# A change to a kernel

A Trainium2 kernel in Tile. Each change is traced through the code before it is run; then its result is given, and at the end why.

## The inputs

From the reference program:

~~~python
D_MODEL = 1024
BATCH = 1
SEQ = 2048
DEPTH = 1
CHUNK = 64
N_MEM = 256
D_MIX = D_MODEL
D_RNN = D_MIX // 2
D_ATT = D_MIX - D_RNN
N_RNN_BLOCKS = 8
RNN_BLOCK = D_RNN // N_RNN_BLOCKS
CONV_WIDTH = 4
RG_LRU_C = 8.0
N_ATT_HEADS = 8
ATT_HEAD_DIM = D_ATT // N_ATT_HEADS
LEFT_CHUNKS = 8
BAND = (LEFT_CHUNKS + 1) * CHUNK
REL_CLIP = 128
N_XHEADS = 4
XHEAD_DIM = D_MODEL // N_XHEADS
N_GROUPS = 4
EXPERTS_PER_GROUP = 8
N_EXPERTS = N_GROUPS * EXPERTS_PER_GROUP
TOP_K = 2
D_EXPERT = D_MODEL // 2
MOE_BLOCK = 128
D_IN_PROJ = 2 * D_RNN + 3 * D_ATT
EPS = 1e-6
NEG_INF = -1e30
kernel_name = 'hymba_style_streaming_hybrid_block'
~~~

The reference program's inputs, by name, type and shape:

~~~text
x: float32 [1, 2048, 1024]
mem: float32 [1, 256, 1024]
ln1_w: float32 [1, 1024]
w_in: float32 [1, 1024, 2560]
conv_w: float32 [1, 4, 512]
conv_b: float32 [1, 512]
rnn_wa: float32 [1, 8, 64, 64]
rnn_ba: float32 [1, 512]
rnn_wx: float32 [1, 8, 64, 64]
rnn_bx: float32 [1, 512]
rnn_lambda: float32 [1, 512]
rel_bias: float32 [1, 8, 257]
gn_rnn_w: float32 [1, 512]
gn_att_w: float32 [1, 512]
w_out: float32 [1, 1024, 1024]
ln2_w: float32 [1, 1024]
mem_norm_w: float32 [1024]
xq_w: float32 [1, 1024, 1024]
xk_w: float32 [1, 1024, 1024]
xv_w: float32 [1, 1024, 1024]
xo_w: float32 [1, 1024, 1024]
ln3_w: float32 [1, 1024]
router_group_w: float32 [1, 1024, 4]
router_group_b: float32 [1, 4]
router_expert_w: float32 [1, 4, 1024, 8]
router_expert_b: float32 [1, 4, 8]
expert_gate_w: float32 [1, 32, 1024, 512]
expert_up_w: float32 [1, 32, 1024, 512]
expert_down_w: float32 [1, 32, 512, 1024]
final_norm_w: float32 [1024]
~~~

## The kernel

This version passes the check below. Parts that the changes do not touch are left out, as marked.

~~~python
from contextlib import ExitStack
import numpy as np
import concourse.bass as bass
import concourse.tile as tile
from concourse import mybir
from concourse.bass import ds, MemoryType
from concourse.masks import make_identity
F32 = mybir.dt.float32
F32R = mybir.dt.float32r
BF16 = mybir.dt.bfloat16
I32 = mybir.dt.int32
U32 = mybir.dt.uint32
# ... lines 13 to 15 left out
ET = mybir.EngineType
PSUM = MemoryType.PSUM
DRAM = MemoryType.DRAM
P = 128
S = 2048
D = 1024
KC = D // P
TB = 512
NTB = S // TB
NT = S // P
# ... lines 26 to 28 left out
NE = 32
DE = 512
CAP = 2560
# ... lines 32 to 35 left out
PV = dict(ln1=(0, 8), ln2=(8, 8), memw=(16, 8), gn=(24, 8), convw=(32, 16), convb=(48, 4),
          ba=(52, 4), bx=(56, 4), lam=(60, 4), ln3=(64, 8))
NPV = 72
def f32(ap):
    return ap.bitcast(F32)
class K:
    def __init__(self, tc, a, out, dbg=None):
        self.tc, self.nc, self.a, self.out, self.dbg = tc, tc.nc, a, out, dbg or {}
    def mm3(self, ps, lh, ll, rh, rl, start, stop):
        mm = self.nc.tensor.matmul
        mm(ps, lh, rh, start=start, stop=False)
        mm(ps, lh, rl, start=False, stop=False)
        mm(ps, ll, rh, start=False, stop=stop)
# ... lines 49 to 57 left out
    def consts(self, cp, dp):
# ... lines 59 to 74 left out
        self.h3_d = dp.tile([S + P, D], F32, name="h3_d")
        self.acc_d = dp.tile([S + P, D], F32, name="acc_d")
        self.tab_d = dp.tile([NE * CAP, 2], I32, name="tab_d")
        self.lst_d = dp.tile([1, 2 * 64], I32, name="lst_d")
    def col(self, name, i):
        o, _ = PV[name]
# ... lines 81 to 94 left out
    def split_w(self, raw, shape, eng="mix", pool=None, lo=None):
        nc = self.nc
        wt = (pool or self.pw).tile([P, 2] + shape, F32R, name="w_hl", tag="w")
# ... lines 98 to 124 left out
    def make_h(self, t, rbs):
        nc, a = self.nc, self.a
        for k in range(KC):
            xt = self.pt2.tile([P, TB], F32, name="xt", tag="t2")
# ... lines 129 to 135 left out
    def memory_side(self, pm, between):
# ... lines 137 to 140 left out
        def load(nm, m):
            w = self.php.tile([P, KC, P], F32, name="wkv", tag="t4")
            nc.sync.dma_start(out=w, in_=a[nm][m])
            return w
        raw = []
# ... lines 146 to 151 left out
        rows = []
# ... lines 153 to 173 left out
        for nm in ("xk", "xv"):
# ... lines 175 to 177 left out
            for m in range(KC):
                if nm == "xk" and m == 0:
                    raw.pop(0)
                    wt = wt0
                else:
                    w = raw.pop(0) if raw else load(nm, m)
                    wt = [self.split_w(w[:, 4 * q:4 * q + 4], [4, P], pool=self.pmw) for q in range(2)]
# ... lines 185 to 199 left out
    def fold(self, kv):
# ... lines 201 to 204 left out
        def load():
            for nm in ("xqT", "xo"):
                for h in range(4):
                    raw = []
                    for k in range(2):
                        w = self.php.tile([P, D], F32, name="wqo", tag="t4")
                        nc.sync.dma_start(out=w, in_=a[nm][h, :, k])
                        raw.append(w)
                    for n in range(2):
                        yield [self.split_w(w[:, n * TB:(n + 1) * TB], [TB], pool=self.pmw, lo=eng)
                               for w, eng in zip(raw, (nc.vector, nc.gpsimd))]
# ... lines 216 to 222 left out
        nxt = [next(loads)]
# ... lines 224 to 285 left out
    def load_w(self, c, g):
        nc = self.nc
        wt = self.pw.tile([P, 2, KC, P], F32R, name="w_hl", tag="w")
        for q in range(2):
            ks = slice(4 * q, 4 * q + 4)
            w = self.pt2.tile([P, 4, P], F32, name="w_raw", tag="t2")
# ... lines 292 to 313 left out
    def step(self, c, t, st, wts, gh, gl, fill, h):
# ... lines 315 to 318 left out
        def run(g):
            r = None
            for r in self.proj(wts[g], h):
                fill(cnt[0])
                cnt[0] += 1
            return r
# ... lines 325 to 345 left out
        for gi in range(2):
            pg = self.psM.tile([P, TB], F32, name="pg", tag="m")
# ... lines 348 to 397 left out
    def attention(self, c, t, st, bias):
# ... lines 399 to 404 left out
        live = {}
# ... lines 406 to 418 left out
        def scores(hd, j):
# ... lines 420 to 433 left out
            nm = self.sm.tile([P, 1], F32, name="nm")
            nc.vector.tensor_scalar_mul(nm, mx, -1.0)
            ls = self.sm.tile([P, 1], F32, name="ls")
            nc.scalar.activation(pr[:, 0:n], pr[:, 0:n], AF.Exp, bias=nm, accum_out=ls)
# ... lines 438 to 441 left out
        def transp(hd, j):
            pr = live.pop((hd, j))
            if j % 2 == 0:
                live["P", hd, j // 2] = self.r2.tile([P, 2, 10, P], F32R, name="PT")
# ... lines 446 to 452 left out
            src = ptp[:, 0:n].rearrange("p (b q) -> p b q", q=P)
            nc.scalar.copy(PT[:, 0, s0:s0 + nb], src)
            nc.vector.tensor_sub(PT[:, 1, s0:s0 + nb], src, f32(PT[:, 0, s0:s0 + nb]))
        def out(hd, pr):
# ... lines 457 to 459 left out
            todo = []
            for u in (4, 3, 2, 1, 0, 5):
# ... lines 462 to 465 left out
                for l in range(2):
                    if u == 0:
                        todo.append((pav[:, 0], lh, PT[:, l, 0]))
                    elif u == 5:
                        todo.append((pav[:, 1], lh, PT[:, l, 9]))
                    else:
                        todo.append((pav, lh, PT[:, l, u:u + 5:4]))
            for ii, (o, lh, rh) in enumerate(todo):
                nc.tensor.matmul(o, lh, rh, start=(ii == 0), stop=(ii == len(todo) - 1))
            own = slice(64 * hd, 64 * hd + 64)
            oth = slice(64 - 64 * hd, 128 - 64 * hd)
            tmp = self.r2.tile([P, 2, P], F32, name="avt")
            nc.scalar.copy(tmp[own], pav[oth])
            nc.vector.tensor_add(ya[own, 2 * pr * P:(2 * pr + 2) * P].rearrange("p (b q) -> p b q", q=P), pav[own], tmp[own])
        def done():
            nc.gpsimd.dma_start(out=self.yT[t][:, 4 + c], in_=ya)
            self.acc_sq(1, t, c, ya)
        units = [(hd, j) for hd in range(2) for j in range(4)]
        slots = [[] for _ in range(13)]
        for i, (hd, j) in enumerate(units):
            slots[i].append(lambda hd=hd, j=j: scores(hd, j))
            slots[i + 3].append(lambda hd=hd, j=j: transp(hd, j))
            if j % 2 == 1:
                slots[i + 5].append(lambda hd=hd, j=j: out(hd, j // 2))
        slots[0].append(vprep)
        slots[12].append(done)
        return slots
    def acc_sq(self, grp, t, c, y):
        nc = self.nc
        d = self.q2_d[grp][t]
        sq = self.pt2.tile([P, TB], F32, name="sq", tag="t2")
        nc.gpsimd.tensor_tensor(sq, y, y, op=ALU.mult)
        if c > 0:
            pq = self.pt2.tile([P, TB], F32, name="sqp", tag="t2")
            nc.sync.dma_start(out=pq, in_=d)
            nc.gpsimd.tensor_tensor(sq, sq, pq, op=ALU.add)
        nc.gpsimd.dma_start(out=d, in_=sq)
    def wout_load(self, k):
        nc = self.nc
        w = self.php.tile([P, D], F32, name="wo_raw", tag="t4")
        nc.sync.dma_start(out=w, in_=self.a["w_out"][:, k])
        if k < 5:
            wt = self.pw.tile([P, 2, D], F32R, name="w_hl", tag="w")
            nc.scalar.copy(wt[:, 0], w)
            nc.gpsimd.tensor_tensor(wt[:, 1], w, f32(wt[:, 0]), op=ALU.subtract)
            self.wo.append((wt[:, 0], wt[:, 1]))
        else:
            th = self.php.tile([P, D], F32R, name="wo_h", tag="t4")
            tl = self.php.tile([P, D], F32R, name="wo_l", tag="t4")
            nc.scalar.copy(th, w)
            nc.vector.tensor_sub(tl, w, f32(th))
            self.wo.append((th, tl))
    def mix_load(self, ht):
        nc = self.nc
        t, hf = divmod(ht, 2)
        cs = slice(256 * hf, 256 * hf + 256)
        q = self.pt2.tile([P, 2, 256], F32, name="q2l", tag="t2")
        ys = []
        for grp in range(2):
            nc.sync.dma_start(out=q[:, grp], in_=self.q2_d[grp][t][:, cs])
            yt = self.php.tile([P, 4, 256], F32, name="yt", tag="t4")
            nc.sync.dma_start(out=yt, in_=self.yT[t][:, 4 * grp:4 * grp + 4, cs])
            ys.append(yt)
# ... lines 529 to 532 left out
        return ys, self.rstd(self.sm, pss, 512, 4, "r1")
    def mix(self, ld):
        nc = self.nc
        ys, r = ld
# ... lines 537 to 541 left out
        for g in range(KC):
            y = ys[g // 4][:, g % 4]
            nc.vector.scalar_tensor_tensor(y, y, self.col("gn", g), rv[:, g // 4], op0=ALU.mult, op1=ALU.mult)
            m = self.pt2.tile([P, 2, 256], F32R, name="mix", tag="t2")
            nc.scalar.copy(m[:, 0], y)
            nc.vector.tensor_sub(m[:, 1], y, f32(m[:, 0]))
            out.append(m)
        return out
    def out_tile(self, it, mx, fill=None):
        nc = self.nc
        i = it % 2
        xr = self.php.tile([P, D], F32, name="xrow", tag="t4")
        nc.sync.dma_start(out=xr, in_=self.a["x"][it * P:(it + 1) * P])
        tok = slice(i * P, (i + 1) * P)
        ss = self.sm.tile([P, 2], F32, name="ss1")
        for n in range(2):
            cs = slice(n * TB, (n + 1) * TB)
            if fill is None:
# ... lines 560 to 562 left out
            o = pool.tile([P, TB], F32, name="po", tag=tag)
            for k in range(KC):
                self.mm3(o, mx[k][:, 0, tok], mx[k][:, 1, tok], self.wo[k][0][:, cs], self.wo[k][1][:, cs],
                         k == 0, k == KC - 1)
                if fill is not None and k % 4 == 3:
                    fill()
            nc.vector.tensor_add(xr[:, cs], xr[:, cs], o)
            ins = nc.scalar.activation(o, xr[:, cs], AF.Square, accum_out=ss[:, n:n + 1])
# ... lines 571 to 573 left out
    def front(self, ctx2, after_attention):
        nc, tc, a = self.nc, self.tc, self.a
        with ExitStack() as ctx:
            E = ctx.enter_context
            self.sm = E(tc.tile_pool(name="f_sm", bufs=4))
            self.pt2 = E(tc.tile_pool(name="f_t2", bufs=21))
            self.php = E(tc.tile_pool(name="f_t4", bufs=12))
            self.pw = E(tc.tile_pool(name="f_w", bufs=5))
            self.psA = E(tc.tile_pool(name="f_psA", bufs=2, space=PSUM))
            self.psM = E(tc.tile_pool(name="f_psM", bufs=2, space=PSUM))
# ... lines 584 to 589 left out
            self.pmw = mem.enter_context(tc.tile_pool(name="f_memw", bufs=7, side="right"))
            self.psF = mem.enter_context(tc.tile_pool(name="f_psF", bufs=4, space=PSUM))
            wts, pre, mk = [], [], None
            def between(m):
# ... lines 594 to 596 left out
                elif m > 3:
                    pre.append(next(mk))
            kv = self.memory_side(pm, between)
            fold = self.fold(kv)
            slots = [[] for _ in range(20)]
            def first(i):
                for _ in range(6):
                    next(fold, None)
                if i == 5:
                    for _ in fold:
                        pass
                    mem.close()
                    self.psS = E(tc.tile_pool(name="f_psS", bufs=1, space=PSUM))
                    self.psT = E(tc.tile_pool(name="f_psT", bufs=1, space=PSUM))
                    self.r2 = R("r_2", 2)
                    self.r3 = R("r_3", 3)
                    self.r4 = R("r_4", 4)
            slots[:6] = [[lambda i=i: first(i)] for i in range(6)]
# ... lines 615 to 625 left out
            for c in range(NC4):
# ... lines 627 to 630 left out
                for t in range(NTB):
                    h = self.load_h(t) if c else pre + list(mk)
                    if c == 0 and t + 1 < NTB:
# ... lines 634 to 636 left out
                        for i in range(6, 10):
                            slots[i].append(lambda: pre.append(next(mk)))
                    if (c, t) == (1, 1):
                        slots[6].append(self.table_init)
                    if t == 0 and c:
                        slots[2].append(lambda c=c, w=wts: w.append(self.load_w(c, 4)))
                    if t == NTB - 1:
                        for k in range(4):
                            slots[2 + 2 * k].append((lambda k=k: nxt_w.append(self.load_w(c + 1, k))) if c + 1 < NC4
                                                    else (lambda k=k: self.wout_load(k)))
                        slots[5].append((lambda: nxt_g.append(gates(c + 1))) if c + 1 < NC4
                                        else (lambda: lds.append(self.mix_load(0))))
# ... lines 649 to 651 left out
                    self.step(c, t, st, wts, gts[0], gts[1], fill, h)
                    if t == 0:
                        for hd in range(2):
                            bt = self.r2.tile([P, 640], F32, name="bias")
                            nc.sync.dma_start(out=bt, in_=a["band"][2 * c + hd])
                            bias.append(bt)
                    new = self.attention(c, t, st, bias)
                    late = slots[10:]
                    slots = new + [[] for _ in range(10)]
                    for i, l in enumerate(late):
# ... lines 662 to 667 left out
            def fill2():
                if flat:
                    for f in flat.pop(0):
                        f()
            mx = self.mix(lds.pop(0))
# ... lines 673 to 675 left out
            for ht in range(8):
                if ht + 1 < 8:
                    lds.append(self.mix_load(ht + 1))
                for i in range(2):
                    it = 2 * ht + i
                    ins = self.out_tile(it, mx, fill2 if it < 4 else None)
                    if i == 0 and ht + 1 < 8:
                        nxt = self.mix(lds.pop(0))
                    if it == 3:
                        while flat:
# ... lines 686 to 688 left out
                    if it > 3:
                        with tc.issue_after(ins.ins if hasattr(ins, "ins") else ins):
                            next(load_A, None)
                mx = nxt
            for _ in load_A:
                pass
    def route_consts(self, cp):
# ... lines 696 to 700 left out
        nc.gpsimd.iota(self.rowbase, pattern=[[CAP, NE]], base=0, channel_multiplier=0,
# ... lines 702 to 711 left out
        self.run = cp.tile([P, NE], BF16, name="run")
        nc.vector.memset(self.run, 0.0)
# ... lines 714 to 719 left out
    def phase2(self):
        nc, tc, a = self.nc, self.tc, self.a
        with ExitStack() as ctx:
            p1 = ctx.enter_context(tc.tile_pool(name="p2_1", bufs=1, reuse_waits="tile"))
            p2 = ctx.enter_context(tc.tile_pool(name="p2_2", bufs=2, reuse_waits="tile"))
            p4 = ctx.enter_context(tc.tile_pool(name="p2_4", bufs=15, reuse_waits="tile"))
# ... lines 726 to 731 left out
            def load_VO():
                for k in range(KC):
                    vt = p1.tile([P, 2, D], F32R, name=f"vo{k}")
                    nc.sync.dma_start(out=f32(vt[:, 1]), in_=self.VO_d[:, k])
                    VO.append(vt)
            ln3 = p1.tile([P, D], F32, name="ln3")
            nc.sync.dma_start(out=ln3, in_=a["ln3"])
            rs2 = self.rstd(p1, self.ss2, D, NT, "rs2")
            T4 = lambda name, shape, dt=F32: p4.tile([P] + shape, dt, name=name, tag="t4")
            def transp_split(src, hi, lo, qs=(0, 1)):
                for q in qs:
                    pt = psT.tile([P, 4, P], F32, name="pt")
                    for k in range(4):
                        nc.tensor.transpose(pt[:, k], src[:, (4 * q + k) * P:(4 * q + k + 1) * P], self.ident)
                    nc.scalar.copy(hi[:, 4 * q:4 * q + 4], pt)
                    if lo is not None:
# ... lines 748 to 759 left out
            def stage_s(i, s, n):
                xh, xl = s["xT"]
                r = rs2[:, i:i + 1]
                if n == 0:
                    s["pr"] = T4("pr", [4, NMEM])
                    for nm in ("mx", "nm", "ls", "rl"):
                        s[nm] = p2.tile([P, 4], F32, name=nm, tag=nm)
                sc = psC.tile([P, 2, NMEM], F32, name="sc")
                pr = s["pr"]
                mx, nm, ls, rl = (s[n_] for n_ in ("mx", "nm", "ls", "rl"))
                hs = slice(2 * n, 2 * n + 2)
                for k in range(KC):
                    self.mm3(sc, xh[:, k], xl[:, k], At[k][:, 0, hs], At[k][:, 1, hs], k == 0, k == KC - 1)
                nc.vector.tensor_reduce(mx[:, hs], sc, axis=AX.X, op=ALU.max)
                nc.vector.tensor_scalar(nm[:, hs], mx[:, hs], r, -1.0, op0=ALU.mult, op1=ALU.mult)
                for h in range(2 * n, 2 * n + 2):
                    nc.scalar.activation(pr[:, h], sc[:, h % 2], AF.Exp, scale=r, bias=nm[:, h:h + 1],
# ... lines 777 to 785 left out
            def stage_v(i, s):
# ... lines 787 to 790 left out
                for n in range(2):
                    cs = slice(n * TB, (n + 1) * TB)
                    po = psP.tile([P, TB], F32, name="po")
                    for k in range(KC):
                        self.mm3(po, qh[:, k], ql[:, k], VO[k][:, 0, cs], VO[k][:, 1, cs], k == 0, k == KC - 1)
                    nc.vector.tensor_add(x2[:, cs], x1[:, cs], po)
                    nc.scalar.activation(x1[:, cs], x2[:, cs], AF.Square, accum_out=ss[:, n:n + 1])
                    s["x2"] = x2
                    if n == 0:
                        yield
                rows = slice(i * P, (i + 1) * P)
                nc.gpsimd.dma_start(out=self.acc_d[rows], in_=x2)
# ... lines 803 to 805 left out
                if i == NT - 1:
                    yield
                h3 = T4("h3", [D])
                nc.vector.scalar_tensor_tensor(h3, x2, r3, ln3, op0=ALU.mult, op1=ALU.mult)
                (nc.sync if i == NT - 1 else nc.gpsimd).dma_start(out=self.h3_d[rows], in_=h3)
                yield
            def stage_rt(i, s, qs=(0, 1)):
                if 0 in qs:
                    s["xt"] = T4("xt", [KC, P])
                transp_split(s["x2"], s["xt"], None, qs)
            def stage_rl(i, s):
                xt = s["xt"]
                pl = ps1.tile([P, 36], F32, name="pl", tag="ps1")
                for k in range(KC):
                    nc.tensor.matmul(pl, xt[:, k], self.wr[:, k], start=(k == 0), stop=(k == KC - 1))
                self.route(p2, ps1, i, pl, s["r3"])
            S_ = [{} for _ in range(NT + 1)]
# ... lines 823 to 827 left out
            for i in range(NT - 1):
# ... lines 829 to 841 left out
                if i + 2 < NT:
                    stage_t(i + 2, S_[i + 2])
                v = stage_v(i, S_[i])
                next(v)
                if i == NT - 2:
                    stage_p(i + 1, S_[i + 1])
                next(v)
            stage_rt(NT - 2, S_[NT - 2])
            v = stage_v(NT - 1, S_[NT - 1])
            next(v)
            stage_rl(NT - 2, S_[NT - 2])
            self.rstd(p2, self.ss2[:, 0:1], D, 1, "r3")
            stage_rt(NT - 1, S_[NT - 1], (0,))
            next(v)
            stage_rt(NT - 1, S_[NT - 1], (1,))
            stage_rl(NT - 1, S_[NT - 1])
            next(v)
    def route(self, p2, ps1, i, pl, r3):
# ... lines 860 to 862 left out
        nc.vector.scalar_tensor_tensor(lg[:, 0:4], pl[:, 0:4], r3, self.rb36[:, 0:4], op0=ALU.mult, op1=ALU.add)
        nc.vector.scalar_tensor_tensor(lg[:, 8:40], pl[:, 4:36], r3, self.rb36[:, 4:36], op0=ALU.mult, op1=ALU.add)
# ... lines 865 to 870 left out
        ge = p2.tile([P, 4], F32, name="ge")
        gs = p2.tile([P, 1], F32, name="gs")
        nc.scalar.activation(ge, lg[:, 0:4], AF.Exp, bias=ngm, accum_out=gs)
# ... lines 874 to 880 left out
        nc.vector.tensor_tensor(lgm, lg[:, 8:40].rearrange("p (g e) -> p g e", g=4),
                                pen.unsqueeze(2).to_broadcast([P, 4, 8]), op=ALU.add)
# ... lines 883 to 889 left out
        wt = p2.tile([P, 4], F32, name="wt")
        nm1 = p2.tile([P, 1], F32, name="nm1")
        nc.vector.tensor_scalar_mul(nm1, e8[:, 0:1], -1.0)
        nc.scalar.activation(wt[:, 2:3], e8[:, 1:2], AF.Exp, bias=nm1)
        nc.vector.tensor_scalar_add(wt[:, 3:4], wt[:, 2:3], 1.0)
        rw = p2.tile([P, 1], F32, name="rw")
        nc.vector.reciprocal(rw, wt[:, 3:4])
        nc.vector.tensor_mul(wt[:, 0:1], rw, gp)
        nc.vector.tensor_mul(wt[:, 1:2], wt[:, 0:1], wt[:, 2:3])
# ... lines 899 to 905 left out
        nc.tensor.matmul(pp, self.ones_b, self.run, start=False, stop=True)
        nc.vector.tensor_add(self.run, self.run, ms)
# ... lines 908 to 918 left out
        nc.vector.tensor_copy(pair[:, :, 1].bitcast(F32), wt[:, 0:2])
        st = [nc.gpsimd.indirect_dma_start(
            out=self.tab_d, out_offset=bass.IndirectOffsetOnAxis(ap=dsti[:, k:k + 1], axis=0),
            in_=pair[:, k], in_offset=None) for k in range(2)]
        self.tc.declare_no_dep(st[1].ins, st[0].ins, reason="a place in the lists each")
    def slots(self, cp):
        nc, tc = self.nc, self.tc
        with tc.tile_pool(name="sl", bufs=1, side="right") as p, tc.tile_pool(name="sl_ps", bufs=1, space=PSUM, side="right") as ps:
            pc = ps.tile([P, NE], F32, name="pc")
            nc.tensor.matmul(pc, self.ones_b, self.run, start=True, stop=True)
            pcc = ps.tile([NE, 1], F32, name="pcc")
            nc.tensor.matmul(pcc, self.run, self.ones_b[:, 0:1], start=True, stop=True)
# ... lines 931 to 941 left out
            pe = ps.tile([1, NE], F32, name="pe")
            nc.tensor.matmul(pe, self.iotap[0:NE], R, start=True, stop=True)
            self.es = cp.tile([1, NE], I32, name="es")
            nc.vector.tensor_copy(self.es, pe)
    def overflow(self, p, pt, st):
        nc = self.nc
        b1 = p.tile([NE, 1], F32, name="b1")
        nc.vector.tensor_scalar(b1, self.rank, 3.0, 64.0, op0=ALU.is_lt, op1=ALU.mult)
        b2 = p.tile([NE, 1], F32, name="b2")
        nc.vector.tensor_scalar(b2, self.rank, 16.0, 64.0, op0=ALU.is_lt, op1=ALU.mult)
        base = p.tile([NE, 1], F32, name="base")
        nc.vector.tensor_scalar(base, b1, b2, 128.0, op0=ALU.add, op1=ALU.add)
        j16 = p.tile([NE, 16], F32, name="j16")
        nc.vector.tensor_scalar(j16, self.iota32[0:NE, 0:16], 128.0, base, op0=ALU.mult, op1=ALU.add)
        f2 = p.tile([NE, 16], F32, name="f2")
        nc.vector.tensor_scalar(f2, j16, self.cnt, None, op0=ALU.is_lt)
        inc = p.tile([NE, 16], F32, name="inc")
        nc.vector.tensor_tensor_scan(inc, self.ones[0:NE, 0:16], f2, 0.0, op0=ALU.mult, op1=ALU.add)
        totb = p.tile([NE, 1], BF16, name="totb")
        nc.vector.tensor_copy(totb, inc[:, 15:16])
        po = pt[0:NE, 0:1]
        nc.tensor.matmul(po, self.tri[0:NE, 0:NE], totb, start=True, stop=True)
        pn = pt[0:1, 1:2]
        nc.tensor.matmul(pn, totb, self.ones_b[0:NE, 0:1], start=True, stop=True)
        self.n_over = p.tile([1, 2], I32, name="n_over")
        nc.vector.tensor_copy(self.n_over[:, 0:1], pn)
        nc.vector.tensor_scalar_min(self.n_over[:, 1:2], pn, 1.0)
        off = p.tile([NE, 1], F32, name="off")
        nc.vector.tensor_copy(off, po)
        od = p.tile([NE, 16], F32, name="od")
        nc.vector.scalar_tensor_tensor(od, inc, off, f2, op0=ALU.add, op1=ALU.mult)
        i64 = p.tile([NE, 64], F32, name="i64")
        nc.gpsimd.iota(i64, pattern=[[1, 64]], base=1, channel_multiplier=0, allow_small_or_imprecise_dtypes=True)
        val = p.tile([NE, 16], F32, name="val")
        nc.vector.tensor_scalar_mul(val, j16, 1.0 / 64)
        ecap = p.tile([NE, 1], F32, name="ecap")
        nc.vector.tensor_scalar_mul(ecap, self.iotap[0:NE], float(CAP // 64))
        nc.vector.tensor_scalar(val, val, ecap, None, op0=ALU.add)
        pl = pt[0:1, 128:256].rearrange("p (a b) -> p a b", a=2)
        sel = st[0:NE].rearrange("p (a b) -> p a b", a=16)
        for j in range(16):
            nc.vector.tensor_scalar(sel[:, j], i64, od[:, j:j + 1], None, op0=ALU.is_equal)
        for j in range(16):
            nc.tensor.matmul(pl[:, 0], val[:, j:j + 1], sel[:, j], start=(j == 0), stop=(j == 15))
        for j in range(16):
            nc.tensor.matmul(pl[:, 1], self.iotap[0:NE], sel[:, j], start=(j == 0), stop=(j == 15))
        li = p.tile([1, 2, 64], I32, name="li")
        nc.vector.tensor_copy(li, pl)
        nc.sync.dma_start(out=self.lst_d, in_=li.rearrange("p a b -> p (a b)"))
    def moe(self):
# ... lines 992 to 1001 stand in the diff
            p3f = pool("m_f", 1)
            psX = pool("m_psX", 1, space=PSUM)
            psG = pool("m_psG", 3, space=PSUM)
# ... lines 1005 to 1053 stand in the diff
                xv = b.xs[0:n].rearrange("p (k r) -> p k r", r=KC)
                for k in range(KC):
                    nc.tensor.transpose(px[:, k], xv[:, :, k], self.ident[0:n, 0:n])
                if n == P:
                    xh = p3.tile([P, KC, P], F32R, name="xh")
                    xl = p3.tile([P, KC, P], F32R, name="xl")
                    b.x = [(xh, 0), (xh, 1), (xl, 0)]
                else:
                    xr = pxr.tile([P, KC, P], F32R, name="xr")
                    xh, xl = xr[:, :, 0:n], xr[:, :, n:2 * n]
# ... lines 1064 to 1081 stand in the diff
                n = b.n
                lo = T2("lo", [P, DE])
                nc.scalar.copy(lo[0:n], pg[n:2 * n])
                nc.vector.tensor_add(lo[0:n], lo[0:n], pg[0:n])
                return lo
            def act(b, pg):
                n = b.n
                g = whole(b, pg, "g")
                th = T2("th", [P, DE])
                nc.scalar.activation(th[0:n], g[0:n], AF.Tanh, scale=0.5)
                nc.vector.scalar_tensor_tensor(th[0:n], th[0:n], 1.0, g[0:n], op0=ALU.add, op1=ALU.mult)
                b.sg = th
            def hmid(b, pu):
                n = b.n
                u = whole(b, pu, "u")
                nc.vector.scalar_tensor_tensor(b.sg[0:n], b.sg[0:n], b.wh[0:n], u[0:n], op0=ALU.mult, op1=ALU.mult)
            def htrans(b):
                n = b.n
                ph = psH.tile([P, 4, n], F32, name="ph", tag="ph")
                hv = b.sg[0:n].rearrange("p (k r) -> p k r", r=4)
                for k in range(4):
                    nc.tensor.transpose(ph[:, k], hv[:, :, k], self.ident[0:n, 0:n])
                if n == P:
                    hth = T2("hth", [P, 4, P], F32R)
                    htl = T2("htl", [P, 4, P], F32R)
                    b.h = [(hth, 0), (hth, 1), (htl, 0)]
                else:
                    ht = T2("ht", [P, 4, P], F32R)
                    hth, htl = ht[:, :, 0:n], ht[:, :, n:2 * n]
                    b.h = [(ht, 0), (ht, 1)]
                nc.scalar.copy(hth, ph)
                nc.vector.tensor_sub(htl, ph, f32(hth))
            def add_rows(b, ys, op=ALU.add):
# ... lines 1115 to 1147 stand in the diff
                ss = pti.tile([P, 1], F32, name="fss")
                nc.scalar.activation(f32(junk)[0:n].rearrange("p a b -> p (a b)"), src[0:n], AF.Square, accum_out=ss[0:n])
                r = self.rstd(pti, ss, D, 1, "fr")
                nc.vector.scalar_tensor_tensor(dst[0:n], src[0:n], r[0:n], fw[0:n], op0=ALU.mult, op1=ALU.mult)
            def out_rows(b, src):
                return nc.gpsimd.indirect_dma_start(out=self.out[0], in_=src[0:b.n], in_offset=None,
                                             out_offset=bass.IndirectOffsetOnAxis(ap=b.ti[0:b.n, 0:1], axis=0),
                                             bounds_check=S - 1, oob_is_err=False)
            def acc_rows(b, dst):
                nc.gpsimd.indirect_dma_start(out=dst[0:b.n], out_offset=None, in_=self.acc_d,
# ... lines 1158 to 1192 stand in the diff
                    nc.vector.tensor_add(b.rows[0:b.n], b.rows[0:b.n], ys[0:b.n])
                    norm(b.new, b.rows, b.n)
                def end(l):
                    for _ in l.step:
# ... lines 1197 to 1230 stand in the diff
                def step(n):
# ... lines 1232 to 1284 stand in the diff
                for b in last.blks:
                    add_rows(b, b.rows, ALU.bypass)
                n = nc.values_load(self.n_over[0:1, 0:1], min_val=0, max_val=64)
                def listed(i, name, bound):
                    v = pti.tile([1, 1], I32, name="ue")
                    nc.sync.dma_start(out=v, in_=self.lst_d[:, ds(i, 1)])
                    return nc.values_load(v[0:1, 0:1], engines=[ET.SP], min_val=0, max_val=bound)
                with tc.For_i(0, n, 1) as i:
# ... lines 1293 to 1311 stand in the diff
    def dump(self, name, tiles):
        if name in self.dbg:
            for i, t in enumerate(tiles):
                self.nc.sync.dma_start(out=self.dbg[name][i], in_=t)
    def build(self, stop=9):
        tc = self.tc
        with ExitStack() as ctx:
            cp = ctx.enter_context(tc.tile_pool(name="const", bufs=1))
            dp = ctx.enter_context(tc.tile_pool(name="scr", bufs=1, space=DRAM))
            self.consts(cp, dp)
            self.rnn_consts(cp)
            self.route_consts(cp)
            with ExitStack() as c2:
                def load_A():
# ... lines 1326 to 1328 left out
                    for i, t in enumerate(self.x1_pre):
                        self.nc.sync.dma_start(out=t, in_=self.x1_d[i])
                    for k in range(KC):
                        t = pa.tile([P, 2, 4, NMEM], F32R, name=f"At{k}")
                        self.nc.scalar.dma_start(out=f32(t[:, 1]), in_=self.A_d[:, k])
                        self.At.append(t)
                        yield
# ... lines 1336 to 1343 left out
                self.dump("x2", [self.acc_d])
                self.dump("h3", [self.h3_d])
# ... lines 1346 to 1349 left out
def prep(inp):
# ... lines 1351 to 1354 left out
    o["xT"] = x.T.reshape(KC, P, NTB, TB).transpose(2, 1, 0, 3)
# ... lines 1356 to 1365 left out
    for gi, s in enumerate(("rnn_wa", "rnn_wx")):
# ... lines 1367 to 1372 left out
    def put(name, arr):
        st, n = PV[name]
        pv[:, st:st + n] = arr.reshape(n, P).T
    put("ln1", f("ln1_w")[0])
    put("ln2", f("ln2_w")[0])
    put("memw", f("mem_norm_w"))
    put("gn", np.concatenate([f("gn_rnn_w")[0], f("gn_att_w")[0]]))
    put("convw", f("conv_w")[0].reshape(4, 4, P).transpose(1, 0, 2))
    put("convb", f("conv_b")[0])
    put("ba", f("rnn_ba")[0])
    put("bx", f("rnn_bx")[0])
    put("lam", f("rnn_lambda")[0])
    put("ln3", f("ln3_w")[0])
# ... lines 1386 to 1391 left out
    o["wr"] = np.concatenate([f("router_group_w")[0], f("router_expert_w")[0].transpose(1, 0, 2).reshape(D, NE)],
                             axis=1).reshape(KC, P, 36).transpose(1, 0, 2)
# ... lines 1394 to 1396 left out
    o["gate"] = f("expert_gate_w")[0]
    o["up"] = f("expert_up_w")[0]
    o["down"] = f("expert_down_w")[0]
    return {k: np.ascontiguousarray(v, dtype=np.float32) for k, v in o.items()}
def kernel(**inputs):
# ... lines 1402 to 1405 left out
    for name, arr in prep(inputs).items():
        arrays[f"in_{name}_dram"] = arr
        aps[name] = nc.dram_tensor(f"in_{name}_dram", arr.shape, F32, kind="ExternalInput").ap()
# ... lines 1409 to 1413 left out
~~~

## The check

Each version is built for the chip and then run in the instruction-level simulator with its race detector on. The run must end, and the outputs must be finite and agree with the reference within bounds. A version can fail by a data race, a semaphore race, a deadlock, NaN or inf, wrong values, a read of memory that it has not written, or a refusal by the build. The simulator fills memory that was never written with NaN and refuses most reads of bytes that still belong to an earlier tile. Tile gives a tile its slot at its first write; tiles of one tag take their slots in the order in which the code first writes them, while other ready work may be reordered; a deadlock over slots is found when the kernel is built.

## Change 1, to the kernel above

~~~diff
--- before.py
+++ after.py
@@ -992,10 +992,11 @@
         nc, tc, a = self.nc, self.tc, self.a
         with ExitStack() as ctx:
             pool = lambda name, bufs, **kw: ctx.enter_context(tc.tile_pool(name=name, bufs=bufs, reuse_waits="tile", **kw))
-            praw = pool("m_raw", 3)
-            pw = pool("m_w", 7)
-            pti = pool("m_ti", 5)
-            p4 = pool("m_4", 3)
+            praw = pool("m_raw", 7)
+            pw = pool("m_w", 13)
+            pti = pool("m_ti", 8)
+            pxs = pool("m_xs", 2)
+            pys = pool("m_ys", 2)
             p2 = pool("m_2", 8)
             pxr = pool("m_xr", 2)
             p3 = pool("m_3", 3)
@@ -1005,49 +1006,59 @@
             psH = pool("m_psH", 1, space=PSUM)
             psY = pool("m_psY", 2, space=PSUM)
             T2 = lambda name, shape, dt=F32: p2.tile(shape, dt, name=name, tag="t2")
+            CH = 1024
             class Weights:
                 def __init__(w):
                     w.todo, w.raw, w.ready = [], [], []
+                    w.used = []
                 def add(w, e):
-                    w.todo += [(nm, e, half) for nm in ("gate", "up", "down") for half in range(2)]
-                def load(w, eng=nc.sync):
-                    if w.todo:
-                        nm, e, half = w.todo.pop(0)
-                        raw = praw.tile([P, 2048], F32, name="w_raw")
+                    w.todo += [(nm, e, q) for nm in ("gate", "up", "down") for q in range(4)]
+                def load(w):
+                    while len(w.raw) < 7 and w.todo:
+                        nm, e, q = w.todo.pop(0)
+                        raw = praw.tile([P, CH], F32, name="w_raw")
                         src = a[nm][ds(e, 1)].rearrange("o (p r) f -> (o p) (r f)", p=P)
-                        eng.dma_start(out=raw, in_=src[:, half * 2048:(half + 1) * 2048])
+                        nc.sync.dma_start(out=raw, in_=src[:, q * CH:(q + 1) * CH])
                         w.raw.append(raw)
-                def split(w):
-                    if not w.raw:
+                def split(w, n=1):
+                    for _ in range(n):
                         w.load()
-                    if w.raw:
-                        raw = w.raw.pop(0)
-                        wt = pw.tile([P, 2, 2048], F32R, name="w_hl")
-                        for q in range(2):
-                            s_ = slice(q * 1024, (q + 1) * 1024)
-                            nc.scalar.copy(wt[:, 0, s_], raw[:, s_])
-                            nc.vector.tensor_sub(wt[:, 1, s_], raw[:, s_], f32(wt[:, 0, s_]))
-                        w.ready.append(wt)
-                        while len(w.raw) < 3 and w.todo:
+                        if w.raw and (len(w.used) < 13 or w.used[-13]):
+                            w.used.append(False)
+                            raw = w.raw.pop(0)
+                            wt = pw.tile([P, 2, CH], F32R, name="w_hl")
+                            nc.scalar.copy(wt[:, 0], raw)
+                            nc.vector.tensor_sub(wt[:, 1], raw, f32(wt[:, 0]))
+                            w.ready.append((wt, len(w.used) - 1))
                             w.load()
                 def take(w):
                     if not w.ready:
                         w.split()
                     return w.ready.pop(0)
+            class Matrix:
+                def __init__(m):
+                    m.q = []
+                def __getitem__(m, i):
+                    while len(m.q) <= i:
+                        m.q.append(w.take())
+                    return m.q[i][0]
+                def done(m, i):
+                    w.used[m.q[i][1]] = True
             class Blk:
                 pass
-            def gather(row, n):
+            def index(row, n):
                 b = Blk()
                 b.n = n
                 b.ti = pti.tile([P, 2], I32, name="ti")
                 nc.sync.dma_start(out=b.ti[0:n], in_=self.tab_d[ds(row, n)])
+                return b
+            def fetch(b):
+                n = b.n
+                b.xs = pxs.tile([P, D], F32, name="xs")
+                nc.gpsimd.indirect_dma_start(out=b.xs[0:n], out_offset=None, in_=self.h3_d,
+                                             in_offset=bass.IndirectOffsetOnAxis(ap=b.ti[0:n, 0:1], axis=0))
                 b.wh = pti.tile([P, 1], F32, name="wh")
                 nc.vector.tensor_scalar_mul(b.wh[0:n], b.ti[0:n, 1:2].bitcast(F32), 0.5)
-                xs = p4.tile([P, D], F32, name="xs", tag="t4")
-                nc.gpsimd.indirect_dma_start(out=xs[0:n], out_offset=None, in_=self.h3_d,
-                                             in_offset=bass.IndirectOffsetOnAxis(ap=b.ti[0:n, 0:1], axis=0))
-                b.xs = xs
-                return b
             def xtrans(b):
                 n = b.n
                 px = psX.tile([P, KC, n], F32, name="px", tag="px")
@@ -1064,18 +1075,21 @@
                     b.x = [(xr, 0), (xr, 1)]
                 nc.scalar.copy(xh, px)
                 nc.vector.tensor_sub(xl, px, f32(xh))
-            def gu(b, w0, w1):
+            def gu(b, m, mid=None, done=True):
                 pg = psG.tile([P, DE], F32, name="pg")
                 np_ = len(b.x)
                 for k in range(KC):
-                    wt = w0 if k < 4 else w1
-                    cs = slice((k % 4) * DE, (k % 4 + 1) * DE)
+                    wt = m[k // 2]
+                    cs = slice((k % 2) * DE, (k % 2 + 1) * DE)
                     for i, (x, l) in enumerate(b.x):
                         nc.tensor.matmul(pg, x[:, k], wt[:, l, cs], start=(k == 0 and i == 0),
                                          stop=(k == KC - 1 and i == np_ - 1))
-                    if k == 3:
-                        yield None
-                yield pg
+                    if k % 2:
+                        if done:
+                            m.done(k // 2)
+                        if k < KC - 1 and mid:
+                            mid(k // 2)
+                return pg
             def whole(b, pg, name):
                 if b.n == P:
                     return pg
@@ -1115,33 +1129,29 @@
                 nc.gpsimd.indirect_dma_start(out=self.acc_d, in_=ys[0:b.n], in_offset=None, compute_op=op,
                                              out_offset=bass.IndirectOffsetOnAxis(ap=b.ti[0:b.n, 0:1], axis=0),
                                              bounds_check=S - 1, oob_is_err=False)
-            def down(b, d0, d1, put=add_rows):
+            def down(b, m, put=add_rows, mid=None, done=True):
                 n = b.n
-                ys = p4.tile([P, D], F32, name="ys", tag="t4")
+                ys = pys.tile([P, D], F32, name="ys")
                 for nn in range(2):
                     o = psY.tile([P, TB], F32, name="py")
                     ps = [(k, i) for i in range(2) for k in range(4)] if len(b.h) == 2 else \
                         [(k, i) for k in range(4) for i in range(2)] + [(k, 2) for k in range(4)]
                     for j, (k, i) in enumerate(ps):
                         h, l = b.h[i]
-                        wt = d0 if k < 2 else d1
-                        cs = slice((k % 2) * D + nn * TB, (k % 2) * D + (nn + 1) * TB)
-                        nc.tensor.matmul(o, h[:, k], wt[:, l, cs], start=(j == 0), stop=(j == len(ps) - 1))
+                        nc.tensor.matmul(o, h[:, k], m[k][:, l, nn * TB:(nn + 1) * TB], start=(j == 0),
+                                         stop=(j == len(ps) - 1))
                     yv = ys[0:n, nn * TB:(nn + 1) * TB]
                     if n == P:
                         nc.scalar.copy(yv, o)
                     else:
                         nc.scalar.copy(yv, o[n:2 * n])
                         nc.vector.tensor_add(yv, yv, o[0:n])
-                    if nn == 0:
-                        yield
+                    if nn == 0 and mid:
+                        mid()
+                if done:
+                    for k in range(4):
+                        m.done(k)
                 put(b, ys)
-                yield
-            def run(gen):
-                r = None
-                for r in gen:
-                    pass
-                return r
             tail = []
             def norm(dst, src, n):
                 junk = pxr.tile([P, KC, P], F32R, name="xr")
@@ -1158,35 +1168,35 @@
                                              in_offset=bass.IndirectOffsetOnAxis(ap=b.ti[0:b.n, 0:1], axis=0))
             class Last:
                 def begin(l, blks):
-                    t = f32(pw.tile([P, 2, 2048], F32R, name="w_hl")).rearrange("p a (b d) -> p (a b) d", d=D)
                     l.blks = blks
-                    for i, b in enumerate(blks):
-                        b.rows, b.new = t[:, i], t[:, 2 + i]
+                    for b in blks:
+                        t = f32(pw.tile([P, 2, CH], F32R, name="w_hl"))
+                        b.rows, b.new = t[:, 0], t[:, 1]
                         acc_rows(b, b.rows)
                     l.step = l.steps()
                 def steps(l):
-                    tiles, half = [], []
+                    tiles = []
                     def load():
                         j = len(tiles)
-                        if j < 3:
-                            xt = praw.tile([P, 2, D], F32, name="w_raw")
+                        if j < 6:
+                            xt = praw.tile([P, CH], F32, name="w_raw").rearrange("p (b d) -> p b d", b=1)
+                            rows = slice(j * P, (j + 1) * P)
                         else:
-                            if not half:
-                                w = f32(pw.tile([P, 2, 2048], F32R, name="w_hl"))
-                                half.extend(w[:, q].rearrange("p (b d) -> p b d", d=D) for q in range(2))
-                            xt = half.pop(0)
-                        rows = slice(j * 2 * P, (j + 1) * 2 * P)
-                        nc.sync.dma_start(out=xt, in_=self.acc_d[rows].rearrange("(p b) d -> p b d", b=2))
-                        tiles.append((xt, self.out[0, rows].rearrange("(p b) d -> p b d", b=2)))
-                    for i in range(NT // 2):
-                        while len(tiles) < min(NT // 2, i + 7):
+                            xt = f32(pw.tile([P, 2, CH], F32R, name="w_hl"))
+                            rows = slice((2 * j - 6) * P, (2 * j - 4) * P)
+                        n = xt.shape[1]
+                        nc.sync.dma_start(out=xt, in_=self.acc_d[rows].rearrange("(p b) d -> p b d", b=n))
+                        tiles.append((xt, self.out[0, rows].rearrange("(p b) d -> p b d", b=n)))
+                    for i in range(11):
+                        while len(tiles) < min(11, i + 9):
                             load()
                         if i == 0:
                             yield
                         xt, o = tiles[i]
-                        for q in range(2):
+                        n = xt.shape[1]
+                        for q in range(n):
                             norm(xt[:, q], xt[:, q], P)
-                            if q:
+                            if q == n - 1:
                                 nc.sync.dma_start(out=o, in_=xt)
                             yield
                 def put(l, b, ys):
@@ -1197,34 +1207,32 @@
                         pass
                     st = [out_rows(b, b.new) for b in l.blks]
                     tc.declare_no_dep(st[1].ins, st[0].ins, reason="rows of other tokens")
-            def unit(w, blks, ahead=(), last=None):
-                g0, g1 = w.take(), w.take()
-                ge = gu(blks[0], g0, g1)
-                next(ge)
+            def unit(blks, ahead=(), last=None):
+                g, u, d = Matrix(), Matrix(), Matrix()
                 pend = tail.pop() if tail else None
+                def pump(q):
+                    w.split()
+                def first(q):
+                    if q == 1 and pend:
+                        htrans(pend[0])
+                    if q < 2 or not pend:
+                        w.split()
+                one = len(blks) == 1
+                act(blks[0], gu(blks[0], g, first, one))
                 if pend:
-                    htrans(pend[0])
-                w.split()
-                act(blks[0], next(ge))
-                w.split()
-                if pend:
-                    run(down(*pend))
-                w.split()
+                    down(*pend, mid=w.split)
+                    w.split()
+                else:
+                    w.split()
                 for b in blks[1:]:
-                    act(b, run(gu(b, g0, g1)))
+                    act(b, gu(b, g, lambda q: w.split() if q == 1 else None))
                 for b in ahead[0:1]:
                     xtrans(b)
-                u0, u1 = w.take(), w.take()
-                ge = gu(blks[0], u0, u1)
-                next(ge)
                 w.split()
-                hmid(blks[0], next(ge))
-                for b in ahead[1:]:
-                    xtrans(b)
-                w.split()
-                d0, d1 = w.take(), w.take()
                 put = add_rows
                 if last:
+                    while w.raw:
+                        w.split()
                     last.begin(blks)
                     put = last.put
                     next(last.step)
@@ -1232,53 +1240,57 @@
                     if last:
                         for _ in range(n):
                             next(last.step)
-                if len(blks) == 2:
-                    ge = gu(blks[1], u0, u1)
-                    next(ge)
-                    htrans(blks[0])
-                    step(2)
-                    hmid(blks[1], next(ge))
-                    w.split()
-                    dn = down(blks[0], d0, d1, put)
-                    next(dn)
-                    htrans(blks[1])
+                hmid(blks[0], gu(blks[0], u, pump, one))
+                for b in ahead[1:]:
+                    xtrans(b)
+                w.split()
+                if not one:
+                    def mid(q):
+                        if q == 1:
+                            htrans(blks[0])
+                        step(1)
+                        w.split()
+                    hmid(blks[1], gu(blks[1], u, mid))
+                    down(blks[0], d, put, lambda: (step(1), w.split()), False)
                     step(1)
-                    next(dn)
-                    dn = down(blks[1], d0, d1, put)
-                    step(1)
-                    next(dn)
-                    step(1)
-                    run(dn)
                 else:
-                    tail.append((blks[0], d0, d1))
-                    w.split()
+                    w.split(2)
+                tail.append((blks[-1], d, put))
+            def drain():
+                b, d, put = tail.pop()
+                htrans(b)
+                down(b, d, put)
             order = [0, 16] + [r for q in range(1, 16) for r in (32 - q, q)]
             order.remove(LAST)
             order.append(LAST)
             def expert(i):
-                if i < NE:
-                    e = nc.values_load(self.es[0:1, order[i]:order[i] + 1], engines=[ET.SP], min_val=0, max_val=NE - 1)
-                    w.add(e)
-                    return e
-            def blocks(e, s):
+                if i >= NE:
+                    return []
+                e = nc.values_load(self.es[0:1, order[i]:order[i] + 1], engines=[ET.SP], min_val=0, max_val=NE - 1)
+                w.add(e)
+                s = order[i]
                 sizes = [P, P] if s < 3 else [P, 64] if s < 16 else [P]
-                return [gather(e * CAP + j * P, n) for j, n in enumerate(sizes)]
+                return [index(e * CAP + j * P, n) for j, n in enumerate(sizes)]
             fw = p3f.tile([P, D], F32, name="fw")
             w = Weights()
-            e = expert(0)
-            cur = blocks(e, order[0])
+            cur = expert(0)
+            for b in cur:
+                fetch(b)
             w.load()
+            nxt = expert(1)
             for b in cur:
                 xtrans(b)
             last = Last()
             for i in range(NE):
-                e = expert(i + 1)
-                nxt = blocks(e, order[i + 1]) if e is not None else []
-                unit(w, cur, nxt, last if i + 1 == NE else None)
-                cur = nxt
+                for b in nxt:
+                    fetch(b)
+                after = expert(i + 2)
+                unit(cur, nxt, last if i + 1 == NE else None)
+                cur, nxt = nxt, after
                 if i == 0:
                     nc.sync.dma_start(out=fw, in_=a["fw"])
-                    self.overflow(p3f, psG.tile([P, DE], F32, name="pg"), p4.tile([P, D], F32, name="ov", tag="t4"))
+                    self.overflow(p3f, psG.tile([P, DE], F32, name="pg"), pys.tile([P, D], F32, name="ov", tag="ys"))
+            drain()
             last.end()
             some = nc.values_load(self.n_over[0:1, 1:2], min_val=0, max_val=1)
             with tc.For_i(0, some, 1):
@@ -1293,19 +1305,18 @@
                     u = listed(i, "u", (NE * CAP - P) // 64)
                     e = listed(i + 64, "e", NE - 1)
                     w.add(e)
-                    b = gather(u * 64, P)
+                    b = index(u * 64, P)
+                    fetch(b)
                     xtrans(b)
-                    unit(w, [b])
-                    b, d0, d1 = tail.pop()
-                    htrans(b)
-                    run(down(b, d0, d1))
+                    unit([b])
+                    drain()
                 with tc.For_i(0, n, 1) as i:
                     b = Blk()
                     b.n = P
                     b.ti = pti.tile([P, 2], I32, name="ti")
                     u = listed(i, "u", (NE * CAP - P) // 64)
                     nc.sync.dma_start(out=b.ti, in_=self.tab_d[ds(u * 64, P)])
-                    xs = p4.tile([P, D], F32, name="xs", tag="t4")
+                    xs = pxs.tile([P, D], F32, name="xs")
                     acc_rows(b, xs)
                     norm(xs, xs, P)
                     out_rows(b, xs)
~~~

### Trace

1. The hunks, in order.
 - Pools: `m_raw` 3 to 7, `m_w` 7 to 13, `m_ti` 5 to 8; `m_4` becomes `m_xs` and `m_ys`, 2 each.
 - `Weights`: quarters of 1024 columns, a `used` list, a guard on `used[-13]`. New `Matrix`, which takes quarters lazily. `gather` becomes `index` plus `fetch`.
 - `gu` and `down`: plain functions with `mid` callbacks and `done` marks.
 - `Last`: 2 row tiles and 11 load tiles, 6 from `m_raw` and 5 from `m_w`.
 - `unit`: new order, and the tail now carries a `Matrix`; `drain` added.
 - Driver: indices two experts ahead; `ov` moves to the `ys` tag.
 - Overflow loops use the new helpers.

2. Space per partition. Before: raw 3 x 8192 = 24576, weights 7 x 16384 = 114688, `m_4` 3 x 4096 = 12288, together 151552. After: 7 x 4096 = 28672, 13 x 8192 = 106496, and 4 x 4096 = 16384, together 151552. The only growth is three slots for each small tag of `m_ti`. Constants are partly left out, so the full total cannot be formed.

3. Are the quarter indices right? Gate is 1024 x 512, viewed as 128 partitions by r=8 by 512, so quarter q holds k = 2q and 2q+1. `wt = m[k // 2]` with `cs = slice((k % 2) * DE, ...)` matches. Down is 512 x 1024, r=4, so quarter k is row group k; `m[k][:, l, nn * TB:(nn + 1) * TB]` matches. If each `Matrix` holds its own quarters, the operands are correct in shape and meaning.

4. Does each `Matrix` hold its own quarters? `add` queues 4 gate, 4 up and 4 down quarters per expert. `load` and `split` keep that order into `w.ready`. `__getitem__` does `m.q.append(w.take())`, and `take` does `w.ready.pop(0)`. The owner is therefore whichever matrix is indexed next, with no check of name or expert. The order of first indexing must be g, u, d for every expert.

5. Unit 0: `order[0]` is 0, so two blocks. `gu(blks[0], g, ...)` takes quarters 0-3. `gu(blks[0], u, ...)` takes 4-7. The branch `if not one` calls `down(blks[0], d, put, ..., False)`, which indexes `m[0]` to `m[3]` and takes 8-11. The tail then carries a filled `d`. Two-block units keep the order.

6. Unit 1: `order[1]` is 16, and `[P]` is the size list for s >= 16, so one block and `one` is True (unless the unprinted `LAST` were 16; `st[1]` in `Last.end` needs two blocks, so it is not). Gate takes 12-15. `down(*pend)` reuses 8-11 already held in `d.q`. Up takes 16-19. The branch for one block is only `w.split(2)`; `split` converts quarters but takes none. Then `tail.append((blks[-1], d, put))` runs with `d.q` empty. Quarters 20-23, the down matrix of this expert, sit at the head of the queue. The removed line `d0, d1 = w.take(), w.take()` used to take them here.

7. Unit 2: its first weight access is `act(blks[0], gu(blks[0], g, first, one))`. Inside, `m[0]` with empty `g.q` calls `w.take()`. Does anything index the pending `d` before that? `first` calls `htrans(pend[0])` at q == 1, which reads only `b.sg`, and `w.split()`, which takes nothing. So g takes 20-23, the down quarters of unit 1. Afterwards `down(*pend, mid=w.split)` indexes the old `d` and takes 24-27, the gate quarters of unit 2.

8. Could the build notice? Both kinds are `[P, 2, CH]` F32R tiles in one tag. The gate matmul slices 512 columns of a down quarter; the down matmul slices 512 columns of a gate quarter. Shapes and dtypes agree, every byte read has been written by `split`, and readers are attached to the tile actually read. The swap is legal and silent.

9. Middle and late trips. A one-block unit always leaves 4 quarters untaken, and the next unit's g takes them, so the exchange repeats after each of the units with s >= 16. The totals still return to 12 per expert once `down(*pend)` has run, so u in the following unit is correct again.

10. Can the guard make something fail before values are compared? `take` pops an empty list only if `split` refuses, meaning 13 taken tiles with the oldest not done. At most an old d and a g are open, about 8, so this does not occur. `done` is deferred only for the first of two blocks and set by the second. In the swapped case g marks 20-23 and the old d marks 24-27, so all marks get set.

11. `while w.raw: w.split()` in the last unit would spin if refused. At that point 31 x 12 + 4 = 376 quarters have been taken. Splitting number 384 (index 383) tests `used[370]`. Indices 368-375 belong to the pending down and to g, both finished, whichever got which. The loop ends.

12. Row tiles after it: weight-pool tiles 384 and 385 follow 371 and 372, released. The first nine loads take 6 raw slots and tiles 386-388, following 373-375, released. Tile 389 follows 376 (up quarter 0); it is requested in the second `step(1)`, after the second block's k = 0, 1 matmuls were emitted. Tile 390 follows 377, requested after q = 2. The row total is 6 x 128 + 5 x 256 = 2048. No cycle here.

13. Other slots. `m_ti`: when unit i indexes i+2, the eighth earlier `ti` belongs to unit i-2 at the latest, whose scatters are already emitted. `m_xs`: the two `xs` of a unit are transposed in the unit before, ahead of the next `fetch`. `ov` and `ys` share two slots in order, and `overflow` finishes its use of `ov` on its own. DRAM accesses of `acc_d` and `h3_d` stay on tiles that Tile tracks. In the overflow loop, `unit([b])` then `drain()` indexes g, u, d in order, so that path is unaffected.

14. PSUM: `psG` and `psY` usage keeps the same groups, with start at the first matmul and stop at the last. The interleaved transposes of `htrans` and `xtrans` go to other pools, so other banks. The Trainium skill says `first_mm` clears bits over the whole 2 KiB bank; no bank here holds a second open group.

15. Size of the error. Unit 1's tokens are multiplied by unit 2's gate weights instead of their down matrix, and unit 2's gate uses unit 1's down weights. The products are finite, since weights and activations are ordinary numbers of similar scale. They are added into `acc_d` for every token in the main-loop blocks of these experts, which are half the experts and the ones that follow them. The final normalisation does not remove that.

16. Weighing: nothing found stops the build, deadlocks or races. The out-of-order take in steps 6 and 7 is decided while the program is built and holds on every schedule. The run should end with finite outputs that miss the reference.

Verdict before the run: it gives wrong values (chance of passing: 4 in 100).

### Result

The version deadlocked.

~~~text
DeadlockException: Deadlock detected!
Tile w_hl_23000 (needed by I-22928, BassTileLoopBlock from kernel.py::1304) is waiting for a slot of tag 'w_hl' (without tag= or offset=, a tile's tag is its name) of pool 'm_w' (bufs=13); only 2 of that tag's slots are held (by w_hl_22561, w_hl_22565), but this control-flow block can't start until as many are free as its body uses.
If the tiles on a line above must be live at the same time, raise bufs= for their tag or give some of them another tag.
  line 1421, in kernel: with tile.TileContext(nc) as tc:
~~~

## Trying a fix

The message gives `m_w` bufs=13, two `w_hl` slots held, and a loop block at 1304, the first inner `For_i(0, n, 1)`, that needs its body's slots free. The body converts one expert, 12 quarters; 13 - 2 = 11. The held pair is, by the code, the row tiles of `Last.begin`: each packs `b.rows` with `b.new`, and `add_rows(b, b.rows, ALU.bypass)` reads both inside the outer loop. Before, one tile held all rows: 1 + 6 = 7. The repair must keep only one tile live there. Only `b.rows` is read there, so both rows fit one tile and both `new` another, without more space. Steps 6 and 7 separately found the one-block `d` left unclaimed; it must take its quarters before the next `g`.

~~~diff
--- before.py
+++ after.py
@@ -1170,7 +1170,7 @@
                 def begin(l, blks):
                     l.blks = blks
-                    for b in blks:
-                        t = f32(pw.tile([P, 2, CH], F32R, name="w_hl"))
-                        b.rows, b.new = t[:, 0], t[:, 1]
+                    t = [f32(pw.tile([P, 2, CH], F32R, name="w_hl")) for _ in range(2)]
+                    for i, b in enumerate(blks):
+                        b.rows, b.new = t[0][:, i], t[1][:, i]
                         acc_rows(b, b.rows)
                     l.step = l.steps()
@@ -1256,4 +1256,5 @@
                 else:
                     w.split(2)
+                    d[3]
                 tail.append((blks[-1], d, put))
             def drain():
~~~

One held tile plus 12 body tiles is exactly 13, the same tight fit as before. The `new` tile is now first written after the five loads, so it follows up quarter 1, already finished. `d[3]` claims four quarters in queue order; the guard then looks back past them to finished tiles. The remaining risk is that another tile is held at the loop, or that a slot wait hidden so far appears. The counts favour a pass. Chance of passing: 82 in 100.

The patched version passed the check.

The run confirms that with both `b.rows` in one tile the build gets past the loops and the outputs agree; the patched version was not run on a chip. It cures the fault and keeps the change. The swap of quarters never ran unmended, so `d[3]` is not proven alone. It gives up taking a one-block `d` lazily, and no slot of `m_w` is to spare in that loop.

## Why change 1 failed

The rule that decides the case is the message's own: this control-flow block, the inner loop at 1304, can't start until as many slots of `w_hl` are free as its body uses. A tile made outside but still read in an enclosing loop cannot be given back between that read and the inner loop, since a further trip would read it again. What protected these lines was that `Last.begin` took one `w_hl` tile for both blocks.

The second fault has its own rule: `w.ready` has one order and no labels, so each `Matrix` must be indexed in the order in which `add` queued its quarters.

On a chip. The build stops while the instructions are being ordered, so no program exists and nothing reaches a chip.

The trace in hindsight. Step 13 went wrong. It closed the overflow loop with "`unit([b])` then `drain()` indexes g, u, d in order, so that path is unaffected", checking only the order of indexing. Step 12 placed the two row tiles in slots but did not ask when those slots come free, and closed with "No cycle here". The printed `add_rows(b, b.rows, ALU.bypass)` under `with tc.For_i(0, some, 1):` reads them after all weights of the main loop are done. Step 16 then repeated that nothing deadlocks.

Steps 4 to 8 hold as a reading of the code. The build stopped before any values were compared, and the patched version closes that fault with `d[3]` before `tail.append`, so the wrong values were not seen in a run. The counts in steps 11 and 12 hold for the version that they trace.

To carry over. When a change alters how many tiles a tag uses, count for each loop the slots of that tag that its body uses, plus those held by tiles from outside that are still read in the loop, after it or in a further trip of an enclosing loop, and compare the sum with `bufs`.
